# A change to a kernel

A Trainium2 kernel in Tile. Each change is traced through the code before it is run; then its result is given, and at the end why.

## The inputs

From the reference program:

~~~python
D_MODEL = 1024
BATCH = 1
SEQ = 1024
DEPTH = 1
GRID_W = 64
HEAD_DIM = 64
NA_HEADS = 8
NA_KH_MAX = 8
NA_KW = 16
NA_WIDTH = NA_HEADS * HEAD_DIM
SWA_Q_HEADS = 8
SWA_KV_HEADS = 2
SWA_WINDOW = 128
SWA_BLOCK = 128
SWA_Q_WIDTH = SWA_Q_HEADS * HEAD_DIM
SWA_KV_WIDTH = SWA_KV_HEADS * HEAD_DIM
ROPE_THETA = 500000.0
ROPE_DIM = HEAD_DIM // 4
D_FF = 4 * D_MODEL
IN_WIDTH = 3 * NA_WIDTH + SWA_Q_WIDTH + 2 * SWA_KV_WIDTH + 2 * D_MODEL
IN_SPLITS = [
    NA_WIDTH,
    2 * NA_WIDTH,
    3 * NA_WIDTH,
    3 * NA_WIDTH + SWA_Q_WIDTH,
    3 * NA_WIDTH + SWA_Q_WIDTH + SWA_KV_WIDTH,
    3 * NA_WIDTH + SWA_Q_WIDTH + 2 * SWA_KV_WIDTH,
    3 * NA_WIDTH + SWA_Q_WIDTH + 2 * SWA_KV_WIDTH + D_MODEL,
]
DEEPNORM_ALPHA = (2.0 * DEPTH) ** 0.25
DEEPNORM_BETA = (8.0 * DEPTH) ** -0.25
LN_EPS = 1e-5
MASK_VALUE = -1e30
kernel_name = "hybrid_natten_swa_gated_deepnorm_encoder"
_drawn_inputs = setup_inputs
def setup_inputs(seed: int = 0) -> dict:
    key = jax.random.key(seed)
    ks = jax.random.split(key, 24)
    f32 = jnp.float32
    beta = DEEPNORM_BETA
    def nrm(k, shape, scale):
        return jax.random.normal(k, shape, f32) * scale
    col_scale = jnp.concatenate([
        jnp.ones((2 * NA_WIDTH,), f32), jnp.full((NA_WIDTH,), beta, f32),
        jnp.ones((SWA_Q_WIDTH + SWA_KV_WIDTH,), f32), jnp.full((SWA_KV_WIDTH,), beta, f32),
        jnp.ones((2 * D_MODEL,), f32)])
    w_in = nrm(ks[1], (DEPTH, D_MODEL, IN_WIDTH), D_MODEL ** -0.5) * col_scale
    return {
        "x": jax.random.normal(ks[0], (BATCH, SEQ, D_MODEL), f32),
        "ln0_g": 1.0 + nrm(ks[2], (D_MODEL,), 0.05),
        "ln0_b": nrm(ks[3], (D_MODEL,), 0.02),
        "w_in": w_in,
        "b_in": nrm(ks[4], (DEPTH, IN_WIDTH), 0.02),
        "na_rpb": nrm(ks[5], (DEPTH, NA_HEADS, 2 * NA_KH_MAX - 1, 2 * NA_KW - 1), 0.1),
        "swa_sink": nrm(ks[6], (DEPTH, SWA_Q_HEADS), 0.5),
        "w_branch_na": nrm(ks[7], (DEPTH, NA_WIDTH, D_MODEL), NA_WIDTH ** -0.5 * beta),
        "w_branch_swa": nrm(ks[8], (DEPTH, SWA_Q_WIDTH, D_MODEL), SWA_Q_WIDTH ** -0.5 * beta),
        "w_out": nrm(ks[9], (DEPTH, D_MODEL, D_MODEL), D_MODEL ** -0.5 * beta),
        "b_out": nrm(ks[10], (DEPTH, D_MODEL), 0.02),
        "ln1_g": 1.0 + nrm(ks[11], (DEPTH, D_MODEL), 0.05),
        "ln1_b": nrm(ks[12], (DEPTH, D_MODEL), 0.02),
        "w_ff1": nrm(ks[13], (DEPTH, D_MODEL, D_FF), D_MODEL ** -0.5 * beta),
        "b_ff1": nrm(ks[14], (DEPTH, D_FF), 0.02),
        "w_ff2": nrm(ks[15], (DEPTH, D_FF, D_MODEL), D_FF ** -0.5 * beta),
        "b_ff2": nrm(ks[16], (DEPTH, D_MODEL), 0.02),
        "ln2_g": 1.0 + nrm(ks[17], (DEPTH, D_MODEL), 0.05),
        "ln2_b": nrm(ks[18], (DEPTH, D_MODEL), 0.02),
    }
def setup_inputs(seed=0):
    import zlib
    import numpy as np
    out = dict(_drawn_inputs(seed))
    spreads = {}
    factors = {'ln0_b': 2.981,
     'b_in': 8.0,
     'na_rpb': 8.0,
     'swa_sink': 8.0,
     'w_branch_na': 3.9,
     'w_branch_swa': 5.052,
     'w_out': 3.07,
     'b_out': 3.455,
     'ln1_b': 2.88,
     'b_ff1': 6.77,
     'b_ff2': 3.496,
     'ln2_b': 2.908}
    for name, (base, spread) in spreads.items():
        noise = np.random.default_rng([zlib.crc32(name.encode()), seed]).standard_normal(out[name].shape)
        drawn = base * np.exp(spread * noise) if base else spread * noise
        out[name] = __import__('jax').numpy.asarray(drawn.astype(out[name].dtype))
    for name, factor in factors.items():
        out[name] = (out[name] * factor).astype(out[name].dtype)
    return out
~~~

## The kernel

This version passes the check below. Parts that the changes do not touch are left out, as marked.

~~~python
import math
from contextlib import ExitStack
import numpy as np
import concourse.bass as bass
import concourse.tile as tile
from concourse import mybir
from concourse._compat import with_exitstack
F32 = mybir.dt.float32
F32R = mybir.dt.float32r
AF = mybir.ActivationFunctionType
ALU = mybir.AluOpType
P = 128
D = 1024
S = 1024
NK = D // P
GW = 64
ROWS = S // GW
NCG = 8
DFF = 4096
ALPHA = 2.0 ** 0.25
EPS = 1e-5
NEG = -1e30
C_QK = 0
C_V = 8
C_QB = 12
C_KB = 16
C_VB = 17
C_G = 18
C_F1 = 34
C_G1 = 66
C_B1 = 74
C_G0 = 82
C_B0 = 90
C_R = 98
C_S = 146
N_PAR = 154
B_V = 8
N_AHEAD = 4
# ... lines 39 to 45 stand in the diff
D_V = 20
LO_ON = (2, 3, 4, 5), (1, 3, 5)
RS = 3, 3.5, 4.5, 5.5
HI_AT = -1
HI_ACT = (2, 3, 4, 5), ()
ST0=2
NO_DVE = ()
NO0=4
N_GATES = (2,), (3,), (4,), (), (5, 6, 7)
SPLIT = .25, .45
W_ON = 'v'
CNT = 48, 72
N_PRE = 188
WARM = 18, 4, 4, 2, 0, 4
TAIL = 16
TC = {}
MANUAL = {mybir.EngineType.PE, mybir.EngineType.Activation, mybir.EngineType.DVE, mybir.EngineType.Pool,
          mybir.EngineType.SP}
NQ = 4
STEPS = ((1, "a"), (2, "b"), (6, "a"), (5, "c"), (7, "a"), (3, "c"), (4, "a"))
N_HEAD = 4
PSB = dict(mm=2, s=2, t=2, o=2)
SWAP = [(i + 8) % 16 if i < 16 else i for i in range(32)]
@with_exitstack
def encoder_block(ctx, tc, x, w_in, w_br, w_out, w_ff1, w_ff2, par, rows, rpbp,
                  ident_d, masks_d, rope_d, out):
    nc = tc.nc
    PE, ACT, DVE, POOL = nc.tensor, nc.scalar, nc.vector, nc.gpsimd
    def b32(ap):
        return ap.bitcast(F32)
    cp = ctx.enter_context(tc.tile_pool(name="const", bufs=1))
    r3p = ctx.enter_context(tc.tile_pool(name="r3p", bufs=1))
    r1x, wx = ExitStack(), ExitStack()
    r1p = r1x.enter_context(tc.tile_pool(name="r1p", bufs=1))
    wp = wx.enter_context(tc.tile_pool(name="wp", bufs=3))
    pp = ctx.enter_context(tc.tile_pool(name="pp", bufs=2, space=bass.MemoryType.PSUM))
    dp = ctx.enter_context(tc.tile_pool(name="dp", bufs=1, space=bass.MemoryType.DRAM))
    pstags = ("mm", "s", "t", "o")
    def psum(tag):
        return pp.tile([P, 512], F32, tag=tag, name=f"ps_{tag}", bufs=PSB[tag])
    mhalf = cp.tile([P, 1], F32, name="mhalf")
    POOL.memset(mhalf, -0.5)
    def row_bc(i):
        return rows[i].partition_broadcast(P)
    xn1_d = dp.tile([NCG, P, D], F32, name="xn1_d")
    rr_d = dp.tile([4, D], F32, name="rr_d")
    xr0_d = dp.tile([NCG, P, D], F32, name="xr0_d")
    xr_d = dp.tile([NCG, P, D], F32, name="xr_d")
    us_d = [dp.tile([7, P, 4, 512], F32, name=f"us_d{g}") for g in range(NQ)]
    sg_d = dp.tile([8, 2, 2, P, 512], F32, name="sg_d")
    e_d = dp.tile([8, 8, 31, 24], F32, name="e_d")
    xv = x.rearrange("(g t) d -> g t d", g=NCG)
    ov = out.rearrange("(g t) d -> g t d", g=NCG)
    def ln_stats(z, pool, tag, rstd=True):
        st = pool.tile([P, 2, 6], F32, tag=tag + "st", name="st", bufs=2)
        mv = pool.tile([P, 4], F32, tag=tag + "mv", name="mv", bufs=3)
        for i in range(2):
            DVE.bn_stats(out=st[:, i, :], in_=z[:, i * 512:(i + 1) * 512])
        DVE.bn_aggr(out=mv[:, 0:2], in_=st)
        DVE.tensor_scalar(out=mv[:, 2:3], in0=mv[:, 1:2], scalar1=EPS, scalar2=None, op0=ALU.add)
        if rstd:
            ln_rstd(mv)
        return mv
    def ln_rstd(mv):
        POOL.tensor_tensor(out=mv[:, 3:4], in0=mv[:, 2:3], in1=mhalf, op=ALU.pow)
# ... lines 111 to 115 left out
    W_ENG = dict(v=DVE, p=POOL)[W_ON]
# ... lines 117 to 122 left out
    x1p = ctx.enter_context(tc.tile_pool(name="x1p", bufs=1, side="right", reuse_waits="tile"))
    actx = ExitStack()
    ap = actx.enter_context(tc.tile_pool(name="ap", bufs=2, reuse_waits="tile"))
    def normalise(z, mv):
        POOL.tensor_scalar(out=mv[:, 2:3], in0=mv[:, 0:1], scalar1=mv[:, 3:4], scalar2=-1.0,
                           op0=ALU.mult, op1=ALU.mult)
# ... lines 129 to 137 left out
    ident = cp.tile([P, P], F32, name="ident")
    nc.scalar.dma_start(ident, ident_d)
    prm = cp.tile([P, N_PAR], F32, name="prm")
    nc.sync.dma_start(prm, par)
    snk8 = cp.tile([P, 8], F32, name="snk8")
    def residual_rows():
        t = cp.tile([P, 4, 8], F32, name="rrow")
        for i, (x_, b_) in enumerate(((0, None), (1, 2), (3, None), (4, 5))):
            src = prm[:, C_R + 8 * x_:C_R + 8 * x_ + 8]
            POOL.tensor_scalar(out=t[:, i, :], in0=src, scalar1=ALPHA, scalar2=None, op0=ALU.mult)
            if b_ is not None:
                POOL.tensor_tensor(out=t[:, i, :], in0=t[:, i, :], in1=prm[:, C_R + 8 * b_:C_R + 8 * b_ + 8], op=ALU.add)
        nc.sync.dma_start(rr_d.rearrange("r (p j) -> p r j", j=8), t)
    r01 = x1p.tile([P, 2, D], F32, tag="m", name="r01")
    def residual0(n):
        m = n // 2
        if n % 2 == 0 and m < 4:
            z, ns = ln[:, m // 2, m % 2 * 512:(m % 2 + 1) * 512], slice(m % 2 * 512, (m % 2 + 1) * 512)
            for r, op in enumerate((ALU.mult, ALU.add)):
# ... lines 157 to 160 left out
    def ln0_stats(g):
        ln_mv[g] = ln_stats(ln[:, g, :], cp, "l0", False)
    def ln0_rstd(g):
        mv = ln_mv[g]
        ln_rstd(mv)
        POOL.tensor_scalar(out=mv[:, 2:3], in0=mv[:, 0:1], scalar1=mv[:, 3:4], scalar2=-1.0,
                           op0=ALU.mult, op1=ALU.mult)
    def ln0_norm(g, on_dve=False):
        z, mv = ln[:, g, :], ln_mv[g]
        if on_dve:
            DVE.tensor_scalar(out=z, in0=z, scalar1=mv[:, 0:1], scalar2=mv[:, 3:4], op0=ALU.subtract, op1=ALU.mult)
# ... lines 172 to 184 left out
    def ln0_turn(half, k):
        cs = slice(half * 512, (half + 1) * 512)
        ps = ln_ps[half, k]
        tag = ("vt", "pth", "x2", "ptl")[k % 4]
        t = ap.tile([P, 512], F32, tag=tag, name="t", bufs=2 if tag[0] == "p" else 1)
        aff = dict(bias=prm[:, C_B0 + k:C_B0 + k + 1], scale=prm[:, C_G0 + k:C_G0 + k + 1])
        if k in HI_ACT[half]:
            ACT.activation(hT[:, 0, k, cs], ps, AF.Identity, **aff)
        ACT.activation(t, ps, AF.Identity, **aff)
        if k not in HI_ACT[half]:
            DVE.tensor_copy(hT[:, 0, k, cs], t)
        (POOL if k in LO_ON[half] else DVE).tensor_tensor(out=hT[:, 1, k, cs], in0=t, in1=b32(hT[:, 0, k, cs]),
# ... lines 197 to 203 left out
    def gemm3(ps, w, act, nk=NK, k0=0, first=True, last=True):
        hi, lo = w
        for k in range(nk):
            f, l = first and k == 0, last and k == nk - 1
            PE.matmul(ps, hi[:, k0 + k, :], act(0, k), start=f, stop=False)
            PE.matmul(ps, hi[:, k0 + k, :], act(1, k), start=False, stop=False)
            PE.matmul(ps, lo[:, k0 + k, :], act(0, k), start=False, stop=l)
    def gemm3_steps(ps, w, act):
        hi, lo = w[:2]
        for k in range(NK):
            for i, (a, b) in enumerate(((hi, 0), (hi, 1), (lo, 0))):
# ... lines 215 to 217 left out
    def defer(*fns, pe=False):
        later.append([fns[0], fns[1:], pe])
    def flush(pe=True):
        for e in list(later):
            if e[0] <= 0 and (pe or not e[2]):
                later.remove(e)
                e[1][0]()
                if e[1][1:]:
                    defer(*e[1][1:])
    def proj_v(w, bias, store):
        vv = ap.tile([P, 8, 2, 2, 64], F32R, tag="vv", name="vv")
        store.append(vv)
        for half in range(2):
            ps = psum("mm")
            yield from gemm3_steps(ps, w, lambda part, k: h_perm(part, k, half))
            vt = ap.tile([P, 512], F32, tag="vt", name="vt", bufs=1)
            ACT.activation(vt, ps, AF.Identity, bias=bias, scale=1.0)
            defer(D_V, lambda vt=vt, half=half: turn_v(vv, vt, half), pe=True)
    def proj_swa_v(w, bias, store):
        vv = ap.tile([P, 8, 2, 2, 64], F32R, tag="vv", name="vv")
        store.append(vv)
        vt = [ap.tile([P, 512], F32, tag=t, name="vt") for t in ("pth", "ptl")]
        for half in range(2):
            ps = psum("mm")
            yield from gemm3_steps(ps, w, lambda part, k: h_perm(part, k, half))
            for i in range(2):
                ACT.activation(vt[i].rearrange("p (r g c) -> p g r c", g=NCG, c=8)[:, half * 4:half * 4 + 4],
                               grp(ps)[:, :, i * 8:(i + 1) * 8], AF.Identity, bias=bias, scale=1.0)
        for i in range(2):
            defer(D_V + 4 * i, lambda i=i: turn_v(vv, vt[i], i), pe=True)
    def turn_v(vv, vt, half):
        pt = psum("t")
        for i in range(4):
            PE.transpose(pt[:, i * P:(i + 1) * P], vt[:, i * P:(i + 1) * P], ident)
        pv = pt.rearrange("p (g h f) -> p g h f", g=4, h=2)
        hh = vv[:, half * 4:half * 4 + 4, :, 0, :]
        ACT.copy(hh, pv)
        DVE.tensor_tensor(out=vv[:, half * 4:half * 4 + 4, :, 1, :], in0=pv, in1=b32(hh), op=ALU.subtract)
    def cols(c0):
        return w_in[B_V + (c0 - 1024) // P]
    def cols_na(h):
        return w_in[h]
    def proj_na_qk(h, w, store):
        q = ap.tile([P, S], F32R, tag="q", name="q", bufs=3)
        kh = ap.tile([P, S], F32R, tag="kh", name="kh")
        kl = ap.tile([P, S], F32R, tag="kl", name="kl")
        store.append((q, kh, kl))
        bq, bk = prm[0:64, C_QK + h:C_QK + h + 1], prm[64:P, C_QK + h:C_QK + h + 1]
        for half in range(2):
            cs = slice(half * 512, (half + 1) * 512)
            ps = psum("mm")
            yield from gemm3_steps(ps, w, lambda part, k: h_perm(part, k, half))
            def evac(cs=cs, ps=ps):
                ACT.activation(q[0:64, cs], ps[0:64, :], AF.Identity, bias=bq, scale=1.0)
                ACT.activation(kh[64:P, cs], ps[64:P, :], AF.Identity, bias=bk, scale=1.0)
                ACT.activation(kh[0:64, cs], ps[64:P, :], AF.Identity, bias=bk, scale=1.0)
            def evac2(cs=cs, ps=ps):
                DVE.scalar_tensor_tensor(out=q[64:P, cs], in0=ps[0:64, :], scalar=bq, in1=b32(q[0:64, cs]),
                                         op0=ALU.add, op1=ALU.subtract)
                DVE.scalar_tensor_tensor(out=kl[64:P, cs], in0=ps[64:P, :], scalar=bk, in1=b32(kh[64:P, cs]),
                                         op0=ALU.add, op1=ALU.subtract)
                DVE.tensor_copy(kl[0:64, cs], b32(kl[64:P, cs]))
            defer(0, evac, D_NA, evac2)
    mk = ap.tile([P, 640], F32, tag="mk", name="mk", bufs=1)
    bd = ap.tile([P, 384], F32, tag="x1", name="bd")
    rt = ap.tile([P, 2, S], F32, tag="vv", name="rt")
    def na_bias(h):
        tb = ap.tile([P, 16, 3, 8], F32, tag="x2", name="tb", bufs=1)
        for r in range(16):
            nc.sync.dma_start(tb[r * 8:(r + 1) * 8].rearrange("p a g c -> p a (g c)"),
                              e_d[h, :, 15 - r:31 - r, :])
        POOL.tensor_scalar(out=tb, in0=tb, scalar1=8.0, scalar2=None, op0=ALU.mult)
        bm = ap.tile([P, 896], F32, tag="x1", name="bm")
        for o, g0, n, m in ((0, 0, 3, mk[:, 0:384]), (384, 1, 2, mk[:, 384:640]), (640, 0, 2, mk[:, 384:640])):
            for g in range(n):
                POOL.tensor_tensor(
                    out=bm[:, o + g * P:o + (g + 1) * P].rearrange("p (a c) -> p a c", c=8),
                    in0=tb[:, :, g0 + g, :],
                    in1=m[:, g * P:(g + 1) * P].rearrange("p (a c) -> p a c", c=8), op=ALU.add)
        def bias_of(j):
# ... lines 298 to 303 stand in the diff
        def evac():
            tag = ("x2", "wlo2")[n_rope[0] % 2]
            n_rope[0] += 1
            b.append((ap if tag == "x2" else wp).tile([P, 512], F32, tag=tag, name="qf", bufs=1))
# ... lines 308 to 320 stand in the diff
        store.append((khs, kls))
        for half in range(2):
            ps = psum("mm")
            yield from gemm3_steps(ps, w, lambda part, k: h_perm(part, k, half))
            def hi(kf, half=half):
                for i in range(2):
                    a, b = slice(i * 64, i * 64 + 64), slice(64 - i * 64, 128 - i * 64)
                    ACT.copy(nat(khs[i][a], half), grp(kf[a]))
                    ACT.copy(nat(khs[i][b], half), grp(kf[a]))
            def lo(kf, half=half):
                for i in range(2):
                    a, b = slice(i * 64, i * 64 + 64), slice(64 - i * 64, 128 - i * 64)
                    DVE.tensor_tensor(out=nat(kls[i][a], half), in0=grp(kf[a]), in1=nat(b32(khs[i][a]), half),
                                      op=ALU.subtract)
                    DVE.tensor_copy(nat(kls[i][b], half), nat(b32(kls[i][a]), half))
            rope(ps, prm[:, C_KB:C_KB + 1], half, (hi, lo))
    def proj_swa_q(hp, w, store):
        qs = [ap.tile([P, S], F32R, tag="q", name="q", bufs=3) for _ in range(2)]
        store.extend(qs)
        for half in range(2):
            ps = psum("mm")
            yield from gemm3_steps(ps, w, lambda part, k: h_perm(part, k, half))
            def hi(qf, half=half):
                for i in range(2):
                    a = slice(i * 64, i * 64 + 64)
                    ACT.copy(nat(qs[i][a], half), grp(qf[a]))
            def lo(qf, half=half):
                for i in range(2):
                    a, b = slice(i * 64, i * 64 + 64), slice(64 - i * 64, 128 - i * 64)
                    DVE.tensor_tensor(out=nat(qs[i][b], half), in0=grp(qf[a]), in1=nat(b32(qs[i][a]), half),
                                      op=ALU.subtract)
            rope(ps, prm[:, C_QB + hp:C_QB + hp + 1], half, (hi, lo), D_ROPE2 if hp else D_ROPE)
    def band(j):
        return bd[:, 128:384] if j == 0 else bd[:, 0:256] if j == 7 else bd
    def gate_w(gi, f):
        return cols(2304 + gi * D + f * P)
    def gate_half(i, w, half):
        f, gi = 8 - N_AHEAD + i // 2, i % 2
        ps = psum("mm")
        yield from gemm3_steps(ps, w, lambda part, k: h_perm(part, k, half))
        def evac():
            s_ = wp.tile([P, 512], F32, tag="wlo2" if i == 1 else "whi2", name="sa", bufs=1)
            ACT.activation(s_, ps, AF.Identity, bias=prm[:, C_G + gi * 8 + f:C_G + gi * 8 + f + 1], scale=1.0)
            nc.sync.dma_start(sg_d[f, gi, half], s_)
        defer(0, evac)
    def gate_ahead(i):
        def both(w):
            yield from gate_half(i, w, 0)
            yield from gate_half(i, w, 1)
        return gate_w(i % 2, 8 - N_AHEAD + i // 2), both
    def blocks(todo):
        todo = list(todo)
        got = {}
        def fetch(j):
            raw = dma_w(todo[j][0])
            def split_hi():
                if j not in got:
                    got[j] = w_pair()
                    ACT.copy(got[j][0], raw)
            def split_lo():
                if len(got[j]) == 2:
                    got[j].append(0)
                    W_ENG.tensor_tensor(out=got[j][1], in0=raw, in1=b32(got[j][0]), op=ALU.subtract)
            def both():
                split_hi()
                split_lo()
            defer(D_W[0], split_hi, D_W[1], split_lo)
            return both
        force = {0: fetch(0)}
        yield
        for j, (_, run) in enumerate(todo):
            force[j]()
            if j + 1 < len(todo):
                force[j + 1] = fetch(j + 1)
            yield from run(got[j])
    swa_kv, swa_v, swa_q, na_qk, na_v = [], [], [], [], []
    class Head:
        def __init__(self, n):
            self.n = n
            self.pairs = {}
        def get(self):
            n = self.n
            if n < 8:
                khs, kls = swa_kv[0]
                return (swa_q[n], khs[n // 4], kls[n // 4]), swa_v[0], n // 4, band, n, 4 + n // 2, (n % 2) * 64
            h = n - 8
            return na_qk[h], na_v[h // 2], h % 2, na_bias_of[h], None, h // 2, (h % 2) * 64
    na_bias_of = {}
    heads = [Head(n) for n in range(16)]
    def part_a(s):
        hd, t = heads[s // 4], s % 4
        (q, kh, kl), _, _, bias_of, sink_h, _, _ = hd.get()
        st = ap.tile([P, 8], F32, tag="st", name="st", bufs=4)
        pns = []
        for i in range(2):
            j = 2 * t + i
            c0, c1 = max(j - 1, 0), min(j + 2, 8)
            n = (c1 - c0) * P
            ps = psum("s")
            PE.matmul(ps[:, :n], q[:, j * P:(j + 1) * P], kh[:, c0 * P:c1 * P], start=True, stop=False)
            PE.matmul(ps[:, :n], q[:, j * P:(j + 1) * P], kl[:, c0 * P:c1 * P], start=False, stop=True)
            p = ap.tile([P, 384], F32, tag="ss", name="ss", bufs=6)
            DVE.tensor_tensor_reduce(out=p[:, :n], in0=ps[:, :n], in1=bias_of(j), scale=1.0, scalar=NEG,
                                     op0=ALU.add, op1=ALU.max, accum_out=st[:, i:i + 1])
            pns.append((p, n, c0))
        if sink_h is None:
            DVE.tensor_scalar(out=st[:, 2:4], in0=st[:, 0:2], scalar1=-0.125, scalar2=None, op0=ALU.mult)
        else:
            DVE.tensor_scalar(out=st[:, 2:4], in0=st[:, 0:2], scalar1=snk8[:, sink_h:sink_h + 1],
                              scalar2=-0.125, op0=ALU.max, op1=ALU.mult)
        hd.pairs[t] = pns, st
    def part_e(s):
        if s >= 64:
            return
        hd, t = heads[s // 4], s % 4
        pns, st = hd.pairs[t]
        sink_h = hd.get()[4]
        for i in range(2):
            p, n, c0 = pns[i]
            ACT.activation(p[:, :n], p[:, :n], AF.Exp, bias=st[:, 2 + i:3 + i], scale=0.125,
                           accum_out=st[:, 4 + i:5 + i])
        if sink_h is not None:
            ACT.activation(st[:, 6:8], st[:, 2:4], AF.Exp, bias=prm[:, C_S + sink_h:C_S + sink_h + 1], scale=1.0)
    def part_a2(s):
        if s >= 64:
            return
        hd, t = heads[s // 4], s % 4
        pns, st = hd.pairs[t]
        sink_h = hd.get()[4]
        if sink_h is not None:
            DVE.tensor_tensor(out=st[:, 4:6], in0=st[:, 4:6], in1=st[:, 6:8], op=ALU.add)
        DVE.reciprocal(out=st[:, 6:8], in_=st[:, 4:6])
# ... lines 453 to 458 stand in the diff
        order = []
        for c in range(max(2 * t - 1, 0), min(2 * t + 3, 8)):
            for i in range(2):
                if abs(2 * t + i - c) <= 1:
                    order.append((c, i))
        pth = ap.tile([P, 6, P], F32R, tag="pth", name="pth")
        ptl = ap.tile([P, 6, P], F32R, tag="ptl", name="ptl")
        cut = 3 if order[0][0] == 2 * t - 1 else 2
        pts = []
        for a, b in ((0, cut), (cut, len(order))):
            pt = psum("t")
            for u in range(a, b):
                c, i = order[u]
                p, n, c0 = pns[i]
                PE.transpose(pt[:, (u - a) * P:(u - a + 1) * P], p[:, (c - c0) * P:(c - c0 + 1) * P], ident)
            pts.append((a, b, pt[:, :(b - a) * P].rearrange("p (u f) -> p u f", f=P)))
        for a, b, pv in pts:
            ACT.copy(pth[:, a:b, :], pv)
        between()
        for a, b, pv in pts:
            DVE.tensor_tensor(out=ptl[:, a:b, :], in0=pv, in1=b32(pth[:, a:b, :]), op=ALU.subtract)
        hd.pairs[t] = order, pth, ptl
    def part_c(s):
        hd, t = heads[s // 4], s % 4
        order, pth, ptl = hd.pairs[t]
        _, vv, vi, _, _, o_chunk, o_row = hd.get()
        if t % 2 == 0:
            hd.po = psum("o")
        po = hd.po
        runs = []
        for u, (c, i) in enumerate(order):
            if runs and runs[-1][0] == c:
                runs[-1][2] += 1
            else:
                runs.append([c, u, 1, i])
        runs.sort(key=lambda r: -r[2])
        runs.append(runs.pop(1))
        cols_ = (t % 2) * 256
        nmm = 0
        for c, u, w, i in runs:
            cc = slice(cols_ + i * P, cols_ + (i + w) * P)
            vs = vv[:, c, vi, :, :].rearrange("p a f -> p (a f)")
            main = (po[:, cc], vs, pth[:, u:u + w, :].rearrange("p u f -> p (u f)"))
            corr = (po[0:64, cc], vs[:, 0:64], ptl[:, u:u + w, :].rearrange("p u f -> p (u f)"))
            nmm += 1
            lastrun = nmm == len(runs)
            for m in ((corr, main) if lastrun else (main, corr)):
                PE.matmul(*m, start=(nmm == 1 and m is main), stop=(lastrun and m is main))
        if t % 2 == 1:
            oo = oT[o_row:o_row + 64, o_chunk, (t // 2) * 512:(t // 2 + 1) * 512]
            def evac():
                ACT.copy(oo, po[64:P, :])
                DVE.tensor_tensor(out=oo, in0=po[0:64, :], in1=oo, op=ALU.add)
            if s == 63:
                last_evac.append(evac)
            else:
                evac()
    def fills():
        def na_v_of(hp):
            return (cols(1024 + hp * P),
                    lambda w: proj_v(w, prm[:, C_V + hp:C_V + hp + 1], na_v))
        def na_qk_of(h):
            return cols_na(h), lambda w: proj_na_qk(h, w, na_qk)
# ... lines 522 to 540 left out
    with tc.manual_schedule(engines=MANUAL):
# ... lines 542 to 571 left out
        nc.sync.dma_start(rt, rope_d)
# ... lines 573 to 576 left out
        for i in range(2 * NK + LAG + HB):
# ... lines 578 to 586 left out
            if i == 2:
                split_lo(1)
                warm(WARM[5])
            if i == NK:
                POOL.tensor_scalar(out=snk8, in0=prm[:, C_S:C_S + 8], scalar1=8.0, scalar2=None, op0=ALU.mult)
                residual_rows()
                for r in range(2):
                    nc.sync.dma_start(r01[:, r, :], rr_d[r].partition_broadcast(P))
            for j in range(4):
                if RS[j] == i:
                    ln0_rstd(4 + j)
            if ST0 <= i < ST0 + 4:
                ln0_stats(4 + i - ST0)
            for j in range(4):
                if RS[j] == i + .5:
                    ln0_rstd(4 + j)
            if NO0 <= i < NO0 + 4:
                ln0_norm(4 + i - NO0, i - NO0 in NO_DVE)
            for (h, w), lag in lags:
                j = i - lag - h * NK
                if 0 <= j < NK:
                    if j == 0:
                        next(gates[h][w])
                    for _ in range(3):
                        next(gates[h][w], None)
            flush()
        for e in later:
            e[0] = 0
        flush()
        for _ in gates[1][1]:
            pass
        next(fill)
        last_evac = []
        def steps(s, n, before_b=None, before_c=None):
            part = [int(n * SPLIT[0]), int(n * SPLIT[1])]
            part.append(n - sum(part))
            if 0 <= s + 1 < 64:
                part_a2(s + 1)
            if s + 2 < 64:
                part_a(s + 2)
            pump(part[0])
            if before_b:
                before_b()
            if 0 <= s < 64:
                part_b(s, lambda: part_e(s + 2))
            elif s < 0:
                part_e(s + 2)
            flush(False)
            pump(part[1])
            if before_c:
                before_c()
            if s >= 1:
                part_c(s - 1)
            flush()
            pump(part[2])
        for n in range(0, N_PRE, 4):
            pump(4)
            flush()
            if n % 12 == 0 and n < 96:
                nc.sync.dma_start(e_d[:, n // 12, :, :], rpbp[:, :, 7 - n // 12:31 - n // 12])
            residual0(n // 4)
        oT = r3p.tile([P, 8, S], F32, tag="r3", name="oT")
        K1, K2, T1, T2 = slice(0, 4), slice(4, 8), slice(0, 512), slice(512, 1024)
        def s1_sum(i):
# ... lines 651 to 656 stand in the diff
        for H in range(16):
            if H >= 7 and H - 7 < 8:
                na_bias_of[H - 7] = na_bias(H - 7)
            for i in range(4):
                steps(4 * H - 2 + i, counts[H] // 4)
                if H == 15:
                    if i == 2:
                        head_w0(0)
                    if i == 0:
                        g1 = x1p.tile([P, 4, 512], F32, tag="m", name="g1")
                    else:
                        s1_sum(i - 1)
        graw, gT2, gw, gout, gbank = {}, {}, {}, {}, {}
        gtags = []
        def g_load(p):
            graw[p] = gt[:, 1].rearrange("p (c k n) -> p c k n", c=2, n=P) if p == 3 else \
                xps[p % 2].tile([P, 2, 8, P], F32, tag="m", name="graw")
        def g_fetch(p, c):
            nc.sync.dma_start(graw[p][:, c], cols(2304 + p // 2 * D + p % 2 * 256 + c * P))
        def gB(p, r, c):
            return graw[p][:, c - 1, 4 * (r - 1):4 * r, :]
        def g_sums(p, i):
            def sub(out, a, b):
                DVE.tensor_tensor(out=out, in0=a, in1=b, op=ALU.subtract)
            if i == 6:
                gT2[p] = gp.tile([P, 4, P], F32, tag="ts", name="gT2")
                sub(gB(p, 1, 1), gB(p, 1, 2), gB(p, 1, 1))
                sub(gT2[p], gB(p, 2, 2), gB(p, 1, 1))
            elif i == 7:
                sub(gB(p, 1, 2), gB(p, 2, 2), gB(p, 1, 2))
            elif i == 4:
                sub(gB(p, 2, 1), gB(p, 2, 1), gT2[p])
        def g_src(p, i):
            return gT2[p] if i == 6 else gB(p, *{1: (1, 1), 2: (2, 1), 5: (1, 1), 7: (1, 2), 3: (2, 2), 4: (2, 1)}[i])
        def g_hi(p, i, src=None):
            gtags.append(gtags.pop(0))
            t = gw[p, i] = wp.tile([P, 2, 4, P], F32R, tag=gtags[-1], name="gw", bufs=1)
            ACT.copy(t[:, 0], g_src(p, i) if src is None else src)
        def g_lo(p, i, src=None):
            t = gw[p, i]
            DVE.tensor_tensor(out=t[:, 1], in0=g_src(p, i) if src is None else src, in1=b32(t[:, 0]), op=ALU.subtract)
        def g_mm(p, i):
            which = dict(STEPS)[i]
            first = i in (1, 2, 5)
            if first:
                gbank[p, which] = psum(("mm", "mm", "o", "o")[p] if which == "a" else {"b": "s", "c": "t"}[which])
            ps, w, act = gbank[p, which], gw[p, i], gop[GOP[i]]
            for k in range(4):
                for m, (a, b) in enumerate(((0, 0), (0, 1), (1, 0))):
                    PE.matmul(ps, w[:, a, k, :], act[:, b, k, :], start=(first and k == 0 and m == 0),
                              stop=(k == 3 and m == 2), skip_group_check=True)
        GOP = {1: "A11", 2: "A12", 3: "S4", 4: "A22", 5: "S1", 6: "S2", 7: "S3"}
        gop = dict(A11=hT[:, :, K1, T1], A12=hT[:, :, K2, T1], A22=hT[:, :, K2, T2], S3=hT[:, :, K1, T2])
        def g_prep(p, i, src=None):
            g_hi(p, i, src)
            g_lo(p, i, src)
        def head_prep(p, i):
            g_prep(p, i, heads_w[p][:, 4 * (i - 1):4 * i, :])
        head_w0(1)
        x = n_w[0] % 2
        gtags += ["wlo2", f"whi{x}", f"wlo{x}", f"whi{1 - x}", f"wlo{1 - x}", "whi2"]
        head_prep(0, 1)
        head_prep(0, 2)
        steps(62, TAIL)
# ... lines 721 to 727 left out
        x0p = ctx.enter_context(tc.tile_pool(name="x0p", bufs=1, side="right", reuse_waits="tile"))
# ... lines 729 to 736 left out
        def f_add(out, a, b, op=ALU.add):
# ... lines 738 to 766 left out
        def o_views(c):
            src, hi, lo = oT[:, c, :], oS[c // 2][:, 0, c % 2], oS[c // 2][:, 1, c % 2]
            if c >= 4:
                src = src.rearrange("p (r g c) -> p g r c", g=NCG, c=8)
                hi, lo = (t.rearrange("p (g r c) -> p g r c", g=NCG, c=8) for t in (hi, lo))
            return src, hi, lo
        def o_hi(c):
            src, hi, lo = o_views(c)
            ACT.copy(hi, src)
        def o_lo(c):
            src, hi, lo = o_views(c)
            DVE.tensor_tensor(out=lo, in0=src, in1=b32(hi), op=ALU.subtract)
# ... lines 779 to 928 left out
        def sg_load():
            f, gi, half = k = sgs.pop(0)
# ... lines 931 to 944 left out
        def branch(f, half):
            both = []
            for gi, (act, tag) in enumerate(((o_na, "t"), (o_swa, "o"))):
# ... lines 948 to 950 left out
                both.append(s_)
                DVE.tensor_tensor(out=s_, in0=ps, in1=s_, op=ALU.mult)
            POOL.tensor_tensor(out=mx[:, f, half * 512:(half + 1) * 512], in0=both[0], in1=both[1], op=ALU.add)
# ... lines 954 to 983 left out
    hp = ctx.enter_context(tc.tile_pool(name="hp", bufs=1, side="right", reuse_waits="tile"))
    sp = ctx.enter_context(tc.tile_pool(name="sp", bufs=1, side="right", reuse_waits="tile"))
    qx = ExitStack()
    wq = qx.enter_context(tc.tile_pool(name="wq", bufs=1, side="right", reuse_waits="tile"))
    def op_places(*ns):
        for n in ns:
            ops[n] = hp.tile([P, 2, 4, 512], F32R, tag=HT[n], name="h" + n)
    HT = dict(A11="h0", A12="h1", S1="h2", S2="h3")
    ops = {}
# ... lines 993 to 1012 left out
    def out_evac(g, n):
        ns = slice(n * 512, (n + 1) * 512)
        z = zs[g]
        DVE.tensor_tensor(out=z[:, ns], in0=pss[g, n], in1=z[:, ns], op=ALU.add)
        if n == 0:
            ln1_st[g] = cp.tile([P, 2, 6], F32, tag="l0st", name="st", bufs=2)
        DVE.bn_stats(out=ln1_st[g][:, n, :], in_=z[:, ns])
    def ln1_norm(g):
        mv = cp.tile([P, 4], F32, tag="l0mv", name="mv", bufs=3)
        DVE.bn_aggr(out=mv[:, 0:2], in_=ln1_st[g])
        DVE.tensor_scalar(out=mv[:, 2:3], in0=mv[:, 1:2], scalar1=EPS, scalar2=None, op0=ALU.add)
        POOL.tensor_tensor(out=mv[:, 3:4], in0=mv[:, 2:3], in1=mhalf, op=ALU.pow)
# ... lines 1025 to 1027 left out
    def turn(g):
# ... lines 1029 to 1033 left out
    def turn_evac(g):
        for kk in range(8):
            src = tps[g, kk // 4][:, (kk % 4) * P:(kk % 4 + 1) * P]
            dst = mx[:, kk, tok(g)]
            if kk % 4 == 3:
                DVE.tensor_scalar(out=dst, in0=src, scalar1=prm[:, C_G1 + kk:C_G1 + kk + 1],
                                  scalar2=prm[:, C_B1 + kk:C_B1 + kk + 1], op0=ALU.mult, op1=ALU.add)
# ... lines 1041 to 1043 left out
    def split_op(n, src, ts_):
        hi, lo = ops[n][:, 0, :, ts_], ops[n][:, 1, :, ts_]
        ACT.copy(hi, src)
        DVE.tensor_tensor(out=lo, in0=src, in1=b32(hi), op=ALU.subtract)
    def combine(g):
# ... lines 1049 to 1057 left out
        DVE.tensor_tensor(out=s1, in0=a21, in1=a22, op=ALU.add)
        DVE.tensor_tensor(out=a21, in0=a11, in1=a21, op=ALU.subtract)
        DVE.tensor_tensor(out=s2, in0=a22, in1=a21, op=ALU.subtract)
        split_op("S2", s2, ts_)
        DVE.tensor_tensor(out=a12, in0=a12, in1=s2, op=ALU.subtract)
# ... lines 1063 to 1065 left out
    def split_t(slot, src):
        hi, lo = slot[:, 0, :], slot[:, 1, :]
        if len(src.shape) == 3:
            hi = hi.rearrange("p (k c) -> p k c", k=4)
            lo = lo.rearrange("p (k c) -> p k c", k=4)
        ACT.copy(hi, src)
        DVE.tensor_tensor(out=lo, in0=src, in1=b32(hi), op=ALU.subtract)
    tws = {}
    ring = [tw3[:, i] for i in range(3)]
    def take():
        ring.append(ring.pop(0))
# ... lines 1077 to 1082 left out
        slot = take()
# ... lines 1084 to 1087 left out
    def ff1_mm(p, i):
# ... lines 1089 to 1093 left out
        w, act = tws[p, i], ops[OPERAND[i]]
        for k in range(4):
            hi, lo = w[:, 0, k * P:(k + 1) * P], w[:, 1, k * P:(k + 1) * P]
            for m, (ww, part) in enumerate(((hi, 0), (hi, 1), (lo, 0))):
# ... lines 1098 to 1103 left out
    def late(g):
        for ns in (slice(0, 512), slice(512, 1024)):
            for r, op in enumerate((ALU.mult, ALU.add)):
                POOL.tensor_tensor(out=late_z[g][:, ns], in0=late_z[g][:, ns], in1=rl[:, r, ns], op=op)
        if g >= 5:
            nc.sync.dma_start(xr0_d[g], late_z[g])
    with tc.manual_schedule(engines=MANUAL):
# ... lines 1111 to 1117 left out
        late(2)
        raws = {}
        for g in range(NCG):
# ... lines 1121 to 1127 left out
            if g:
                turn(g - 1)
# ... lines 1130 to 1134 left out
            if g < 5:
                late(g + 3)
# ... lines 1137 to 1157 left out
        waiting = []
        def settle():
            while waiting:
                waiting.pop(0)()
        def act_fn(p, i, n, ps, add, f):
            u = us[p, n] = ufree.pop(0)
            bias = prm[:, C_F1 + 2 * p + f:C_F1 + 2 * p + f + 1]
            if add is None:
# ... lines 1166 to 1168 left out
            DVE.scalar_tensor_tensor(out=u, in0=ps, scalar=bias, in1=add, op0=ALU.add, op1=ALU.add)
# ... lines 1170 to 1173 left out
            waiting.append(rest_of)
# ... lines 1175 to 1195 left out
        qp = ctx.enter_context(tc.tile_pool(name="qp", bufs=1, reuse_waits="tile"))
        for i, n in enumerate(("S3", "S4", "A22")):
            ops[n] = qp.tile([P, 2, 4, 512], F32R, tag=f"q{i}", name="h" + n)
# ... lines 1199 to 1206 left out
        turn(7)
# ... lines 1208 to 1255 left out
        def u_sums(p):
# ... lines 1257 to 1260 left out
            return [lambda: one(7, u11, u11, u21), lambda: one(5, u21, u21, u22, ALU.add),
                    lambda: one(6, u22, u22, u11),
                    lambda: (one(3, u12, u12, u22), ufree.extend((u11, u21, u22, u12)))]
# ... lines 1264 to 1283 left out
        def comb_hi(n):
            ACT.copy(ops[n][:, 0], COMB[n])
        def comb_lo(n):
            DVE.tensor_tensor(out=ops[n][:, 1], in0=COMB[n], in1=b32(ops[n][:, 0]), op=ALU.subtract)
# ... lines 1288 to 1308 left out
        def more_tw():
            del ring[:]
            tw8 = r3p.tile([P, 8, 2, 512], F32R, tag="r3", name="tw8")
            ring.extend(tw8[:, i] for i in range(8))
            ring.extend(tw3[:, i] for i in range(3))
# ... lines 1314 to 1321 left out
        def residual_load(m, src):
            t = rest_tile()
            nc.sync.dma_start(t, src[m // 2][:, m % 2 * 512:(m % 2 + 1) * 512])
            rest.append((m, t))
        def residual():
            m, t = rest.pop(0)
            ns = slice(m % 2 * 512, (m % 2 + 1) * 512)
            POOL.tensor_tensor(out=t, in0=t, in1=xts[0][:, 0, ns], op=ALU.mult)
            POOL.tensor_tensor(out=t, in0=t, in1=xts[0][:, 1, ns], op=ALU.add)
# ... lines 1331 to 1335 left out
        def turn_ring(r):
            r.append(r.pop(0))
# ... lines 1338 to 1385 left out
        def turn_over(i):
            if i == 1:
                t = hp.tile([P, 2, 4, 512], F32, tag="h0", name="w2a")
                wring.extend(t[:, x] for x in range(2))
                load2(0, 1, 1)
            elif i == 2:
                tring.append(slot2("h1"))
# ... lines 1393 to 1404 left out
            elif i == 5:
                sring.append(slot2("h2"))
# ... lines 1407 to 1420 left out
        for n, (p, i) in enumerate(seq):
# ... lines 1422 to 1428 left out
            if n == 12:
                xts.append(x1p.tile([P, 2, D], F32, tag="m", name="rr"))
                xts.append(x0p.tile([P, 4, 512], F32, tag="m", name="rst"))
                residual_rows1()
            ff1_mm(p, i)
            if (p, i) == (NP - 1, 6):
                t = hp.tile([P, 2, 4, 512], F32, tag="h3", name="stg")
                gring.extend(t[:, x] for x in range(2))
                load_s(0)
            for f in tails[:2 if p == 1 else 1]:
                tails.pop(0)()
# ... lines 1440 to 1442 left out
            if i == 4:
                tails.extend(u_sums(p))
# ... lines 1445 to 1465 left out
        def after2(n, j):
# ... lines 1467 to 1471 left out
            else:
                DVE.tensor_tensor(out=z, in0=ps, in1=z, op=ALU.add)
        def residual_add():
            m, t = rest.pop(0)
            z = acc[:, m // 2, m % 2 * 512:(m % 2 + 1) * 512]
            POOL.tensor_tensor(out=z, in0=z, in1=t, op=ALU.add)
        fin = {}
        halves = (slice(0, 512), slice(512, 1024))
        def finals():
            return (cp.tile([P, 2, 6], F32, tag="fst", name="st", bufs=8),
                    cp.tile([P, 8], F32, tag="fmv", name="mv", bufs=8))
        def t1_sum(g, h):
            if h == 0:
                fin[g] = finals()
            junk = sp.tile([P, 512], F32, tag="sn", name="junk", bufs=4)
            ACT.activation(junk, acc[:, g, halves[h]], AF.Identity, bias=0.0, scale=1.0,
                           accum_out=fin[g][1][:, 4 + h:5 + h])
        def t2_add(n, j):
# ... lines 1490 to 1496 left out
            else:
                DVE.tensor_tensor_reduce(out=z, in0=banks2[j, which], in1=z, scale=1.0, scalar=0.0, op0=ALU.add,
                                         op1=ALU.add, accum_out=fin[g][1][:, 4 + h:5 + h])
        def mean(g):
            mv = fin[g][1]
            (POOL if g < 4 else DVE).tensor_scalar(out=mv[:, 0:1], in0=mv[:, 4:5], scalar1=mv[:, 5:6], scalar2=-1.0 / D,
                               op0=ALU.add, op1=ALU.mult)
        def squares(g):
            mv = fin[g][1]
            for h in range(2):
                junk = sp.tile([P, 512], F32, tag="sn", name="junk", bufs=4)
                ACT.activation(junk, acc[:, g, halves[h]], AF.Square, bias=mv[:, 0:1], scale=1.0,
                               accum_out=mv[:, 6 + h:7 + h])
        def rstd(g):
            mv = fin[g][1]
            POOL.tensor_scalar(out=mv[:, 1:2], in0=mv[:, 6:7], scalar1=mv[:, 7:8], scalar2=D * EPS,
                               op0=ALU.add, op1=ALU.add)
            POOL.tensor_tensor(out=mv[:, 3:4], in0=mv[:, 1:2], in1=mhalf, op=ALU.pow)
        def both(g):
            st, mv = fin[g]
            DVE.bn_aggr(out=mv[:, 4:6], in_=st)
            DVE.tensor_scalar(out=mv[:, 1:2], in0=mv[:, 5:6], scalar1=float(D), scalar2=D * EPS, op0=ALU.mult, op1=ALU.add)
            POOL.tensor_tensor(out=mv[:, 3:4], in0=mv[:, 1:2], in1=mhalf, op=ALU.pow)
# ... lines 1520 to 1525 left out
        def gain(g):
            mv = fin[g][1]
            for h, ns in enumerate(halves):
                zn = acc[:, g, ns]
                y = ys[g, h] = late_y[g - 4][:, h, :] if 4 <= g < 7 else zn
                if g == NCG - 1:
                    DVE.scalar_tensor_tensor(out=y, in0=zn, scalar=mv[:, 4:5], in1=rps[0][h], op0=ALU.subtract, op1=ALU.mult)
                else:
                    DVE.scalar_tensor_tensor(out=y, in0=zn, scalar=mv[:, 0:1], in1=rps[0][h], op0=ALU.add, op1=ALU.mult)
# ... lines 1535 to 1537 left out
        def bias(g, hs=(0, 1)):
            for h in hs:
                POOL.tensor_tensor(out=ys[g, h], in0=ys[g, h], in1=xts[0][:, 1, halves[h]], op=ALU.add)
                nc.sync.dma_start(ov[g][:, halves[h]], ys[g, h])
        def scale_bias(g, hs=(0, 1)):
            for h in hs:
                y = ys[g, h]
                DVE.scalar_tensor_tensor(out=y, in0=y, scalar=fin[g][1][:, 3:4], in1=rps[1][h], op0=ALU.mult, op1=ALU.add)
# ... lines 1546 to 1549 left out
        def quarter_bias():
            y = ys[6, 1][:, 0:256]
            POOL.tensor_tensor(out=y, in0=y, in1=xts[0][:, 1, 512:768], op=ALU.add)
            nc.sync.dma_start(ov[6][:, 512:768], y)
        def quarter_both():
            y = ys[6, 1][:, 256:512]
            DVE.scalar_tensor_tensor(out=y, in0=y, scalar=fin[6][1][:, 3:4], in1=rps[1][1][:, 256:512], op0=ALU.mult, op1=ALU.add)
# ... lines 1557 to 1559 left out
        for n in range(L3):
            i = idx(n)
            lastg = n >= NB - 7
            for j in range(4):
# ... lines 1564 to 1583 left out
                if n == 1 and j < 2:
                    for f in tails[:2]:
                        tails.pop(0)()
# ... lines 1587 to 1618 left out
def _masks():
# ... lines 1620 to 1624 left out
    for g in range(3):
        d = 8 * (g - 1) + c[None, :] - c[:, None]
        inner.append(row_ok & (d >= -8) & (d <= 7))
# ... lines 1628 to 1630 left out
    for g in range(3):
        d = 128 * (g - 1) + i[None, :] - i[:, None]
        band.append(np.abs(d) <= 128)
# ... lines 1634 to 1697 left out
~~~

## The check

Each version is built for the chip and then run in the instruction-level simulator with its race detector on. The run must end, and the outputs must be finite and agree with the reference within bounds. A version can fail by a data race, a semaphore race, a deadlock, NaN or inf, wrong values, a read of memory that it has not written, or a refusal by the build. The simulator fills memory that was never written with NaN and refuses most reads of bytes that still belong to an earlier tile. Tile gives a tile its slot at its first write; tiles of one tag take their slots in the order in which the code first writes them, while other ready work may be reordered; a deadlock over slots is found when the kernel is built.

## Change 1, to the kernel above

~~~diff
--- before.py
+++ after.py
@@ -39,7 +39,7 @@
 D_W = 6, 12
 D_NA = 4
 D_ROPE = 4, 22, 8
-D_ROPE2 = 4, 40, 4
+D_ROPE2 = 4, 4, 4
 LAG = 3
 LAG2 = 1
 HB = 2
@@ -298,6 +298,16 @@
             return bm[:, 384:640] if j == 0 else bm[:, 640:896] if j == 7 else bm[:, 0:384]
         return bias_of
     n_rope = [0]
+    in_steps, rope_ops = [], []
+    def rope_step(p):
+        if rope_ops:
+            j = cp.tile([P, 1], F32, tag="junk", name="junk", bufs=2)
+            POOL.tensor_copy(j, p[:, 0:1])
+            rope_ops.pop(0)()
+            if len(rope_ops) % 5 == 1:
+                rope_ops.pop(0)()
+                if rope_ops:
+                    rope_ops.pop(0)()
     def rope(ps, bias, half, then, late=D_ROPE):
         cs = slice(half * 512, (half + 1) * 512)
         b = []
@@ -308,13 +318,24 @@
             ACT.activation(b[0], ps, AF.Identity, bias=bias, scale=1.0)
         def turn():
             qf = b[0]
-            qs = ap.tile([P, 512], F32, tag="vt", name="qs", bufs=1)
-            DVE.stream_shuffle(qs, qf, SWAP)
-            POOL.tensor_tensor(out=qf, in0=qf, in1=rt[:, 0, cs], op=ALU.mult)
-            POOL.tensor_tensor(out=qs, in0=qs, in1=rt[:, 1, cs], op=ALU.mult)
-            POOL.tensor_tensor(out=qf, in0=qf, in1=qs, op=ALU.add)
+            qs = []
+            def shuffle():
+                qs.append(ap.tile([P, 512], F32, tag="vt", name="qs", bufs=1))
+                DVE.stream_shuffle(qs[0], qf, SWAP)
+            ops = [shuffle,
+                   lambda: POOL.tensor_tensor(out=qf, in0=qf, in1=rt[:, 0, cs], op=ALU.mult),
+                   lambda: POOL.tensor_tensor(out=qs[0], in0=qs[0], in1=rt[:, 1, cs], op=ALU.mult),
+                   lambda: POOL.tensor_tensor(out=qf, in0=qf, in1=qs[0], op=ALU.add),
+                   lambda: defer(late[1], lambda: hi(qf), late[2], lambda: lo(qf))]
+            if in_steps:
+                rope_ops.extend(ops)
+                if len(rope_ops) == 5:
+                    rope_ops.pop(0)()
+            else:
+                for op in ops:
+                    op()
         hi, lo = then
-        defer(0, evac, late[0], turn, late[1], lambda: hi(b[0]), late[2], lambda: lo(b[0]))
+        defer(0, evac, late[0], turn)
     def proj_swa_k(w, store):
         khs = [ap.tile([P, S], F32R, tag="kh", name="kh") for _ in range(2)]
         kls = [ap.tile([P, S], F32R, tag="kl", name="kl") for _ in range(2)]
@@ -453,6 +474,7 @@
         for i in range(2):
             p, n, c0 = pns[i]
             DVE.tensor_scalar(out=p[:, :n], in0=p[:, :n], scalar1=st[:, 6 + i:7 + i], scalar2=None, op0=ALU.mult)
+        rope_step(p)
     def part_b(s, between):
         hd, t = heads[s // 4], s % 4
         pns = hd.pairs[t][0]
@@ -651,6 +673,7 @@
             DVE.tensor_tensor(out=g1, in0=b32(hT[:, 0, K1, T2]) if i == 0 else g1,
                               in1=b32(hT[:, 0, K2, T2] if i == 0 else hT[:, 1, (K1, K2)[i - 1], T2]), op=ALU.add)
         counts = [CNT[0]] * 8 + [CNT[1]] * 8
+        in_steps.append(1)
         heads_w = []
         def head_w0(p):
             heads_w.append(dma_w(cols(2304 + p * 256)))
~~~

### Trace

1. Hunks in order.
   - `D_ROPE2 = 4, 40, 4` becomes `4, 4, 4`. This is the delay before `hi` and `lo` for `proj_swa_q` with `hp` nonzero, which write tag "q" (`bufs=3`).
   - New `in_steps`, `rope_ops` and `rope_step(p)`: a POOL copy of `p[:, 0:1]` into "junk" (cp, [P, 1], `bufs=2`), then one to three queued rope operations.
   - `turn` is cut into five closures. `qs` stays on tag "vt" (`bufs=1`), and `hi`/`lo` are deferred by the fifth closure.
   - `part_a2` ends with `rope_step(p)`.
   - `in_steps.append(1)` stands after the `N_PRE` loop and before the head loop.

2. Closures and names. Are `hi`, `lo` and `qs` bound in time? `hi, lo = then` runs before `turn` is ever called, and `qs` gets its tile in `shuffle`, which stands first in `ops`. `p` in `rope_step(p)` is the last loop value, scaled by DVE just above. POOL reads SBUF there, which is legal, and the junk tiles add only a few bytes. Nothing fails here.

3. Can the pop arithmetic lose or reorder operations? One half on an empty list gives 5 entries; the shuffle is popped, leaving 4. Three rope steps then follow: product (3 left), product (2 left), sum (1 left, `1 % 5 == 1`, so the defer is popped too). If a second half arrives with 2 left, the list has 7; popping the sum leaves 6, then the defer leaves 5, then the shuffle leaves 4. With 3 left on arrival the counts are 8, 7, 6, with the same end. Within a half the order is kept, and each `qs` ends before the next shuffle is issued.

4. Yield counts. `gemm3_steps` covers 8 values of k times 3 products, so 24 per half and 48 per block. Totals agree: 188 + 8*48 + 8*72 = 1148, close to 24 blocks of 48 (6 SWA, 12 NA, 6 gates from `N_GATES`). The counting line of `later` and the order in `fills` are left out. The delays are taken as yields, which fits all these constants.

5. Which block is the q projection for `hp=1`? With q1 as block 4 (yields 193 to 240), the old delays would put half 1's `hi` near 240 + 4 + 40 = 284 and its `lo` near 288, plus rounding to a flush. Head 2 is first read by `part_a(8)` at s = 6, which starts at yield 188 + 8*12 = 284, before that `lo`. The passing version therefore cannot have it that late. With q1 as block 2, half 0's `hi` would fall in the pre-loop even under the old delays, which step 7 must judge. Block 3 (yields 145 to 192) is the remaining place: k, v, q0, q1.

6. Half 0 of q1 by hand. Its 24 yields end at 168; `evac` is issued at the flush at 168 and `turn` at 172. `in_steps` is still empty, so all five operations run at once and `hi` is deferred by `late[1]`. Before the change that meant 172 + 40 = 212, issued at the flush at 215 in step s = 0 (212 to 224, parts 3, 5, 4), after `part_e(2)`. Now it means 176, inside the pre-loop, which ends at 188. `steps(-2, ...)` has not started.

7. Does `hi` need anything that is issued later? It is `ACT.copy(nat(qs[i][a], half), grp(qf[a]))`, the first write of the q1 tiles. q0's two tiles hold two of the three "q" slots, and q1's first tile takes the third. Its second tile is the fourth q tile, so that copy must wait until a q0 tile is released. The q0 tiles serve heads 0 and 1; the earliest release is head 0's, after `part_a(0)` to `part_a(3)`. `part_a(3)` is issued at s = 1.

8. Can PE reach `part_a(3)` while ACT stands at that copy? The Trainium skill's PSUM page states that ScalarE's queue is strict FIFO, so ACT work issued later stays behind the copy. Later on ACT are the exponentials of `part_e(0)`, issued at s = -2.
   - DVE's `part_a2(0)` at s = -1 reads the `accum_out` of those exponentials and scales p.
   - At s = 0, `part_b(0)` transposes that p on PE.
   - PE's matmuls of `part_a(3)` at s = 1 come after those transposes. Matmuls start and complete in program order on TensorE, and `manual_schedule(engines=MANUAL)` includes PE and ACT, so the issue order is the order in the code.
   
   The ring is: ACT copy into q1's second tile, PE `part_a(3)`, PE `part_b(0)`, DVE `part_a2(0)`, ACT `part_e(0)`, ACT copy. It cannot be broken. Even earlier, q1 half 1's evacuation on ACT also stands behind the copy.

9. Why did the old value escape? At 215 the ACT copies of `part_b(0)` and the exponentials up to `part_e(2)` were already ahead of `hi`. Before `part_a(3)`, PE had only a few gate matmuls, whose bank had been evacuated. Its two "s" banks need only `part_a(2)`'s reductions on DVE, with six "ss" buffers. So `part_a(3)` could finish and free the slot. This also excludes q1 as block 2 in the passing version, as asked in step 5.

10. Remaining places. Half 1 of q1 turns near 196 in the steps and its three rope steps fall at s = -1, 0, 1, well ahead of s = 6. Tag "vt" is now held for about three steps while a later `proj_v` writes it from ACT; whether such a block follows q3 at once is in the omitted part of `fills`, so nothing is concluded. The junk copy waits only for earlier work.

11. Weighing. The deferred rope queue is consistent on its own. The shortened `D_ROPE2` moves the first write of the fourth q tile ahead of the reads that free its slot, on an in-order ACT queue that those reads depend on. This happens on every schedule, so a slot deadlock found at the build is forecast. The remaining doubt is the unseen block order.

Verdict before the run: it deadlocks (chance of passing: 6 in 100).

### Result

The version deadlocked.

~~~text
DeadlockException: Deadlock detected!
Tile q_766 (needed by I-826, InstTensorCopy from kernel.py::367) is waiting for a slot of tag 'q' (without tag= or offset=, a tile's tag is its name) of pool 'ap' (bufs=3); all of that tag's slots are held by q_686, q_687, q_765.
Tile ps_s_881 (needed by I-882, InstMatmult from kernel.py::441) is waiting for a slot of tag 's' of pool 'pp' (bufs=2); all of that tag's slots are held by ps_s_845, ps_s_850.
If the tiles on a line above must be live at the same time, raise bufs= for their tag or give some of them another tag.
  line 1716, in kernel: with tile.TileContext(nc, **TC) as tc:
~~~

## Why change 1 failed

Another version passed the same check. Against the failing version:

~~~diff
--- before.py
+++ after.py
@@ -39,7 +39,7 @@
 D_W = 6, 12
 D_NA = 4
 D_ROPE = 4, 22, 8
-D_ROPE2 = 4, 4, 4
+D_ROPE2 = 4, 40, 4
 LAG = 3
 LAG2 = 1
 HB = 2
@@ -326,7 +326,7 @@
                    lambda: POOL.tensor_tensor(out=qf, in0=qf, in1=rt[:, 0, cs], op=ALU.mult),
                    lambda: POOL.tensor_tensor(out=qs[0], in0=qs[0], in1=rt[:, 1, cs], op=ALU.mult),
                    lambda: POOL.tensor_tensor(out=qf, in0=qf, in1=qs[0], op=ALU.add),
-                   lambda: defer(late[1], lambda: hi(qf), late[2], lambda: lo(qf))]
+                   lambda: defer(4 if in_steps else late[1], lambda: hi(qf), late[2], lambda: lo(qf))]
             if in_steps:
                 rope_ops.extend(ops)
                 if len(rope_ops) == 5:
~~~

The cause is `D_ROPE2 = 4, 4, 4`. By the trace's count the first half of the second q projection is turned near yield 172, while `in_steps` is still empty, so its `hi` comes due near 176, inside the `N_PRE = 188` loop. `hi` is the first write of that block's tiles. Tag "q" has `bufs=3`: q_686 and q_687 (likely the first projection's) and q_765 hold all three, so the copy I-826 must wait for q_766. A q_686/q_687 slot frees only once head 0 has been read through `part_a(3)`, issued at s = 1.

`lo` follows four yields later, near 180, and its subtraction on DVE reads what `hi` writes. It therefore likely stands on DVE ahead of the `tensor_tensor_reduce` of `part_a(0)`. Those reductions read ps_s_845 and ps_s_850, so both "s" banks stay held, and I-882, likely the first matmul of `part_a(1)`, gets no bank. PE never reaches `part_a(3)`, and the ring closes. `manual_schedule` names PE, ACT and DVE, so the code's order stands.

`D_ROPE2 = 4, 40, 4` cures it. The other differing line sets a delay of 4 only once `in_steps` is set; this half is turned before that, so it gets the 40. `hi` is then due near 212, in step s = 0, behind `part_e(2)` and the reductions that let PE reach `part_a(3)`. The same copy in the first kernel was protected by that 40. The deciding rules, in-order issue and the slot count, come from the code and the message.

On a chip. The build stops while the instructions are being ordered, so no program exists and nothing reaches a chip.

The trace in hindsight. The forecast was right. Steps 6 to 8 decided it: `hi` moved to 176, and the fourth q tile found no slot. The message confirms the three holders.

Step 8's ring runs through the exponentials and `part_b(0)`. It is valid, but PE stops sooner: the message has a matmul waiting for an "s" bank, likely in `part_a(1)`, with `lo` blocking DVE, which the step omits.

Step 8's "Even earlier, q1 half 1's evacuation on ACT" misplaces it: that half's yields end at 192, while `part_e(0)` is issued at 191.

Steps 4 and 5 inferred the block order, and step 9 "only a few gate matmuls", from left-out lines; the result agrees with the early q1 placement. Step 10 places q1's second half too early: by the trace's own count its evacuation is issued at 196 and its turn at the flush at 203, in s = -1 after `part_a2(0)`, so its three rope steps fall at s = 0, 1 and 2. That is still ahead of s = 6. Step 10's "vt" doubt is answered by the passing version, which keeps that queue and that tag.

To carry over. When a delay before a tile's first write is shortened under manual scheduling, count the tag's live tiles at the new place. Then check whether the reads that free a slot depend on that write, on work queued behind it, or on work queued behind work on another engine that reads its result.
